# A change to a kernel

A Trainium2 kernel in Tile for eight cores. Each change is traced through the code before it is run; then its result is given, and at the end why.

## The inputs

From the reference program:

~~~python
D_MODEL = 1024
BATCH = 1
SEQ = 4096
DEPTH = 1
N_META = 16
LRU_WIDTH = 1024
LRU_HEADS = 8
LRU_BLOCK = LRU_WIDTH // LRU_HEADS
CONV_WIDTH = 4
LRU_C = 8.0
RET_HEADS = 8
RET_QK_DIM = 64
RET_V_DIM = 128
RET_QK_WIDTH = RET_HEADS * RET_QK_DIM
RET_WIDTH = RET_HEADS * RET_V_DIM
CHUNK = 128
ROPE_BASE = 10000.0
MIX_WIDTH = LRU_WIDTH + RET_WIDTH
SPLIT_SIZES = (LRU_WIDTH, LRU_WIDTH, RET_QK_WIDTH, RET_QK_WIDTH, RET_WIDTH, RET_WIDTH)
IN_WIDTH = sum(SPLIT_SIZES)
EPS = 1e-6
kernel_name = 'hymba_style_rglru_retention_hybrid'
_first_inputs = setup_float32
_narrow_inputs = setup_float32
~~~

The reference program's inputs, by name, type and shape, before any split over the cores:

~~~text
x: bfloat16 [1, 4096, 1024]
meta_tokens: bfloat16 [16, 1024]
norm_gain: bfloat16 [1, 1024]
w_in: bfloat16 [1, 1024, 5120]
conv_w: bfloat16 [1, 4, 1024]
conv_b: bfloat16 [1, 1024]
w_rg: bfloat16 [1, 8, 128, 128]
b_rg: bfloat16 [1, 1024]
w_ig: bfloat16 [1, 8, 128, 128]
b_ig: bfloat16 [1, 1024]
lru_lambda: bfloat16 [1, 1024]
ret_norm_gain: bfloat16 [1, 1024]
w_out: bfloat16 [1, 2048, 1024]
final_norm_gain: bfloat16 [1024]
~~~

## The kernel

This version passes the check below. Parts that the changes do not touch are left out, as marked.

~~~python
import numpy as np
import ml_dtypes
import concourse.bass as bass
import concourse.tile as tile
from concourse import mybir
from concourse.kernels.custom_comms.operand import get_peer_info
from concourse.libnrt import PhysicalAddress, logical_to_physical_core_id
F32 = mybir.dt.float32
BF = mybir.dt.bfloat16
ACT = mybir.ActivationFunctionType
ALU = mybir.AluOpType
GROUPS = [list(range(8))]
NT = 528
PRE = 16
EPS = 1e-6
SET_EXP = "exp_and_others"
SET_LN = "natural_log_exp_and_others"
SET_SQRT = "sqrt_and_others"
SET_SILU = "silu_and_others"
C_LX, C_LG, C_Q, C_K, C_V, C_RG = 0, 1024, 2048, 2560, 3072, 4096
def input_shard_spec():
    return {}
def _tables():
# ... lines 24 to 32 left out
    mask = np.where(i[None, None, None, :] >= i[:, None, None, None], kin[:, :, :, None], 0.0)
# ... lines 34 to 48 left out
    cf = np.zeros((8, 128, 251), np.float32)
    for r in range(8):
        w = np.zeros((128, 4, 7))
        for j in range(7):
            if j < r:
                w[:, :, j] = np.exp(512.0 * (r - j) * logg)[head_pj]
        cf[r, :, 0:32] = kdec.reshape(128, 32)
        cf[r, :, 32:60] = w.reshape(128, 28)
        m = (np.arange(7) < r).astype(np.float32)
        cf[r, :, 60:67] = m * (np.arange(7) > 0)
        cf[r, :, 67:74] = (1 - m) * (np.arange(7) > 0)
        cf[r, :, 74:81] = m
        f = 1.0 if r == 0 else 0.0
        cf[r, :, 81] = f
        cf[r, :, 82] = 1 - f
        dec = np.exp((271.0 - np.arange(16))[:, None] * logg[None, :]) / 8.0 * f
        cf[r, :16, 83:91] = dec
        cf[r, :, 91:123] = epsk.reshape(128, 32)
        cf[r, :, 123:251] = (p[:, None] // 8) == (p[None, :] // 8)
    wd = np.zeros((8, 128, 28, 128), np.float32)
    wd[:, np.arange(128), :, np.arange(128)] = cf[:, :, 32:60].transpose(1, 0, 2)
    return cb, cs, cf, wd.astype(ml_dtypes.bfloat16)
def _peer0(arm):
    base = arm.logical - arm.logical % 8
    return PhysicalAddress.from_phys(
        logical_to_physical_core_id(base, arm.node_id_4), node_id=arm.node_id_4
    )
def kernel(tc: tile.TileContext, ins: dict, outs: list) -> None:
    nc = tc.nc
    PE, DVE, SC, PL, SP = nc.tensor, nc.vector, nc.scalar, nc.gpsimd, nc.sync
# ... lines 79 to 83 left out
    d_wd = nc.inline_tensor(twd, name="tab_wd")
    d_cf = nc.inline_tensor(tf, name="tab_f")
    from contextlib import ExitStack
    with ExitStack() as es:
        cst = es.enter_context(tc.sbuf_pool(name="cst", bufs=1))
        wp = es.enter_context(tc.sbuf_pool(name="wp", bufs=6))
        big = es.enter_context(tc.sbuf_pool(name="big", bufs=1))
        drp = es.enter_context(tc.tile_pool(name="drp", bufs=1, space=bass.MemoryType.DRAM))
        ps1 = es.enter_context(ExitStack())
        psA = ps1.enter_context(tc.psum_pool(name="psA", bufs=2))
        psB = ps1.enter_context(tc.psum_pool(name="psB", bufs=4))
        pid = SP.partition_id()
        cb = cst.tile([128, 4096], BF, name="cb")
        ident = cst.tile([128, 128], BF, name="ident")
        maskb = cb[:].rearrange("p (n j a c) -> p n a j c", n=4, j=4, a=2)
        cs = cst.tile([128, 2, NT], BF, name="cs")
        cf = cst.tile([128, 251], F32, name="cf")
        kdec = cf[:, 0:32].rearrange("p (n h) -> p n h", n=4)
        wU = cf[:, 32:60]
        mA, nA, mH = cf[:, 60:67], cf[:, 67:74], cf[:, 74:81]
        flg, nflg = cf[:, 81:82], cf[:, 82:83]
        mdec = cf[:16, 83:91]
        rowsum = cf[:, 123:251]
        epsk = cf[:, 91:123].rearrange("p (n h) -> p n h", n=4)
        xs = big.tile([128, 4, 1024], BF, name="xs")
        fg = cst.tile([128, 1024], BF, name="fg")
        wd = big.tile([128, 28, 128], BF, name="wd")
        with tc.sbuf_pool(name="st", bufs=1) as st:
            warm = st.tile([128, 512], BF, name="warm")
            DVE.memset(warm[:], 0.0)
            wps = psB.tile([128, 512], F32, name="wps", tag="B")
            for n in range(16):
                PE.matmul(wps[:], warm[:, 0:128], warm[:], start=True, stop=True)
            vrowN = st.tile([8, 128], BF, name="vrowN")
            vrowA = st.tile([72, 128], BF, name="vrowA")
            xp = st.tile([128, 128], BF, name="xp")
            mt = st.tile([128, 128], BF, name="mt")
            def vload(eng, dst, nm):
                eng.dma_start(out=dst, in_=ins[nm][0, :].rearrange("(t c) -> t c", c=128))
            def load_x(eng, reg, c):
                eng.dma_start(out=xs[:, c, :], in_=x[0, bass.ds(reg * 512 + c * 128, 128), :])
            SC.dma_start(out=ident[:], in_=d_cb[:, 0:128])
            vload(SC, vrowN[:], "norm_gain")
            pid_a = SC.partition_id()
            load_x(SP, pid, 0)
            load_x(SC, pid_a, 2)
            load_x(SP, pid, 1)
            load_x(SC, pid_a, 3)
            SC.preload_act_table_set(SET_LN)
            SP.dma_start(
                out=xp[:],
                in_=x[0, bass.ds(((pid + 7) % 8) * 512 + 496, 16), :].rearrange("t (b c) -> (t b) c", c=128),
            )
            SP.dma_start(out=cf[:], in_=d_cf[bass.ds(pid, 1), :, :].rearrange("o p f -> p (o f)"))
            PL.dma_start(out=mt[:], in_=meta[:, :].rearrange("t (b c) -> (t b) c", c=128))
            PL.dma_start(out=vrowA[0:32, :], in_=ins["conv_w"][0].rearrange("k (t c) -> (k t) c", c=128))
            for n, nm in enumerate(["conv_b", "b_rg", "b_ig", "lru_lambda", "ret_norm_gain"]):
                vload(PL, vrowA[32 + n * 8 : 40 + n * 8, :], nm)
            PL.dma_start(out=fg[:], in_=ins["final_norm_gain"][:].unsqueeze(0).to_broadcast([128, 1024]))
            def load_w(col, name, parts=1):
                t = wp.tile([128, 8, 512], BF, name=name, tag="w")
                n = 512 // parts
                for b in range(parts):
                    SP.dma_start(
                        out=t[:, :, b * n : (b + 1) * n],
                        in_=w_in[0, :, col + b * n : col + (b + 1) * n].rearrange("(k p) c -> p k c", p=128),
                    )
                return t
            w_lx = [load_w(C_LX, "wlx0", 2)]
            w_k = load_w(C_K, "wk")
            wg = big.tile([128, 2, 8, 128], BF, name="wg")
            SP.dma_start(out=wg[:, 0], in_=ins["w_rg"][0].rearrange("h i j -> i h j"))
            SP.dma_start(out=wg[:, 1], in_=ins["w_ig"][0].rearrange("h i j -> i h j"))
            w_lx.append(load_w(C_LX + 512, "wlx1"))
            SP.dma_start(out=cs[:], in_=d_cs[bass.ds(pid, 1)].rearrange("o p a t -> p (o a) t"))
            w_v = [load_w(C_V + 512 * i, f"wv{i}") for i in range(2)]
            w_q = load_w(C_Q, "wq")
            SP.dma_start(out=cb[:], in_=d_cb[:, 128:4224])
            SP.dma_start(out=wd[:], in_=d_wd[bass.ds(pid, 1)].rearrange("o p i c -> p (o i) c"))
            w_lg = [load_w(C_LG + 512 * i, f"wlg{i}") for i in range(2)]
            w_rg = [load_w(C_RG + 512 * i, f"wrg{i}") for i in range(2)]
            w_o = []
            for e in range(2):
                for hf in range(2):
                    t = wp.tile([128, 8, 512], BF, name=f"wo{e}{hf}", tag="w")
                    SP.dma_start(
                        out=t[:],
                        in_=w_out[0, e * 1024 : (e + 1) * 1024, hf * 512 : (hf + 1) * 512].rearrange(
                            "(k p) c -> p k c", p=128
                        ),
                    )
                    w_o.append(t)
            vec = cst.tile([128, 10, 8], F32, name="vec")
            cw = [vec[:, n, :] for n in range(4)]
            convb, lam, rgain, gain = vec[:, 4, :], vec[:, 7, :], vec[:, 8, :], vec[:, 9, :]
            hb = cst.tile([128, 2, 8], F32, name="hb")
            uT = big.tile([128, 8, NT], BF, name="uT")
            xpre = st.tile([128, 128], BF, name="xpre")
            ss = st.tile([128, 5], F32, name="ss")
            rs = st.tile([128, 5], F32, name="rs")
            def sumsq(c, eng):
                src, w = (xs[:, c], 1024) if c < 4 else (xpre[:], 128)
                junk = st.tile([128, 1024], BF, name=f"junk{eng}")
                if eng == 0:
                    SC.activation(junk[:, 0:w], src, ACT.Square, accum_out=ss[:, c : c + 1])
                else:
                    DVE.scalar_tensor_tensor(
                        junk[:, 0:w], src, 1.0, src, ALU.mult, ALU.mult, accum_out=ss[:, c : c + 1]
                    )
            def rstd(c0, c1, src=None):
                SC.activation(
                    rs[:, c0:c1], ss[:, c0:c1] if src is None else src, ACT.Ln, scale=1.0 / 1024, bias=EPS
                )
                SC.activation(rs[:, c0:c1], rs[:, c0:c1], ACT.Exp, scale=-0.5)
            def warmup(n):
                for _ in range(n):
                    PE.matmul(wps[:], warm[:, 0:128], warm[:], start=True, stop=True)
            tps = {}
            def norm_x(c):
                xn = st.tile([128, 1024], BF, name="xn", tag="xn", bufs=2)
                DVE.tensor_scalar(xn[:], xs[:, c], rs[:, c : c + 1], None, ALU.mult)
                return xn
            def norm_t(c, xn, evac):
                tp = psB.tile([128, 8, 128], BF, name="tp", tag="B")
                for k in range(8):
                    PE.transpose(tp[:, k, :], xn[:, k * 128 : (k + 1) * 128], ident[:])
                if c < 3:
                    warmup(2)
                c0 = PRE + c * 128
                DVE.tensor_tensor(
                    uT[:, 0:5, c0 : c0 + 128],
                    tp[:, 0:5, :],
                    gain[:, 0:5].unsqueeze(2).to_broadcast([128, 5, 128]),
                    ALU.mult,
                )
                tps[c] = tp
                if evac:
                    norm_e(c)
            def norm_e(c):
                c0 = PRE + c * 128
                for k in range(5, 8):
                    SC.activation(uT[:, k, c0 : c0 + 128], tps[c][:, k, :], ACT.Copy, scale=gain[:, k : k + 1])
            order = tc.manual_schedule(engines={mybir.EngineType.Activation})
            order.__enter__()
            with tc.manual_schedule(engines={mybir.EngineType.DVE}):
                sumsq(0, 0)
                sumsq(1, 1)
                rstd(0, 2)
                vps = psB.tile([128, 80], BF, name="vps", tag="B")
                PE.transpose(vps[:, 0:8], vrowN[:], ident[:8, :8])
                xn0 = norm_x(0)
                xn1 = norm_x(1)
                DVE.tensor_copy(gain, vps[:, 0:8])
                norm_t(0, xn0, False)
                DVE.tensor_scalar(xpre[:], xp[:], nflg, None, ALU.mult)
                DVE.scalar_tensor_tensor(xpre[:], mt[:], flg, xpre[:], ALU.mult, ALU.add)
                sumsq(2, 0)
                sumsq(4, 0)
                rsp = psB.tile([128, 1], F32, name="rsp", tag="B")
                PE.matmul(rsp[:], rowsum, ss[:, 4:5], start=True, stop=True)
                norm_e(0)
                rstd(4, 5, rsp[:])
                norm_t(1, xn1, True)
                xnp = st.tile([128, 128], BF, name="xnp")
                DVE.tensor_scalar(xnp[:], xpre[:], rs[:, 4:5], None, ALU.mult)
                tpp = psB.tile([128, 128], BF, name="tpp", tag="B")
                PE.transpose(tpp[:], xnp[:], ident[:])
                sumsq(3, 1)
                DVE.tensor_tensor(
                    uT[:, :, 0:PRE],
                    tpp[:].rearrange("p (t b) -> p b t", b=8),
                    gain.unsqueeze(2).to_broadcast([128, 8, PRE]),
                    ALU.mult,
                )
                rstd(2, 4)
                xn2 = norm_x(2)
                xn3 = norm_x(3)
                norm_t(2, xn2, True)
                norm_t(3, xn3, True)
            if True:
                vps2 = psB.tile([128, 72], BF, name="vps2", tag="B")
                PE.transpose(vps2[:], vrowA[:], ident[:72, :72])
                DVE.tensor_copy(vec[:, 0:9, :].rearrange("p a t -> p (a t)"), vps2[:])
                DVE.tensor_scalar(hb[:], vec[:, 5:7, :], 0.5, None, ALU.mult)
                c4 = cst.tile([128, 8], F32, name="c4")
                nc4 = cst.tile([128, 8], F32, name="nc4")
                sp1 = st.tile([128, 4, 8], F32, name="sp1")
                al, e1, ln1, w1 = [sp1[:, n, :] for n in range(4)]
                DVE.tensor_scalar(al, lam, -1.0, None, ALU.mult)
                DVE.tensor_tensor(al, al, lam, ALU.max)
                SC.activation(e1, al, ACT.Exp, scale=-1.0)
                SC.activation(ln1, e1, ACT.Ln, bias=1.0)
                DVE.tensor_scalar(w1, e1, 1.0, -1.0, ALU.add, ALU.add)
                DVE.tensor_scalar(w1, w1, 1e-30, None, ALU.add)
                DVE.tensor_scalar(ln1, ln1, 1e-30, None, ALU.add)
                DVE.reciprocal(w1, w1)
                DVE.tensor_tensor(ln1, ln1, w1, ALU.mult)
                DVE.tensor_tensor(ln1, ln1, e1, ALU.mult)
                DVE.tensor_scalar(al, lam, -1.0, 0.0, ALU.mult, ALU.max)
                DVE.tensor_tensor(ln1, ln1, al, ALU.add)
                DVE.tensor_scalar(c4[:], ln1, 4.0, None, ALU.mult)
                DVE.tensor_scalar(nc4[:], ln1, -4.0, None, ALU.mult)
                SC.preload_act_table_set(SET_EXP)
        kT = big.tile([128, 4, NT], BF, name="kT")
        qT = big.tile([128, 4, 512], BF, name="qT")
        vv = [big.tile([128, 1024], BF, name=f"v{c}") for c in range(4)]
        vm = big.tile([16, 1024], BF, name="vm")
        kt = [big.tile([128, 512], BF, name=f"kt{c}") for c in range(4)]
        ktm = big.tile([16, 512], BF, name="ktm")
        Tc = [big.tile([128, 4, 128], BF, name=f"Tc{c}") for c in range(4)]
        Sall = big.tile([128, 8, 512], BF, name="Sall")
        Sloc = big.tile([128, 512], BF, name="Sloc")
        Ub = [big.tile([128, 4, 128], BF, name=f"Ub{c}") for c in range(4)]
        Lall = big.tile([128, 8, 16], F32, name="Lall")
        Lloc = big.tile([128, 8, 2], F32, name="Lloc")
        hin = big.tile([128, 8], F32, name="hin")
        h15 = big.tile([128, 8], F32, name="h15")
        lq = es.enter_context(tc.sbuf_pool(name="lq", bufs=1))
        a_all = lq.tile([128, 8, NT], F32, name="a_all", tag="at")
        a_t = [a_all[:, j, :] for j in range(8)]
        ti = [lq.tile([128, NT], BF, name=f"ti{j}") for j in range(8)]
        xc = [lq.tile([128, NT], BF, name=f"xc{j}") for j in range(8)]
        b2 = [lq.tile([128, NT], BF, name=f"b2{j}") for j in range(8)]
        hy = [t[:, 0:512] for t in xc]
        lg = [t[:, 0:512] for t in b2]
        with tc.sbuf_pool(name="lru", bufs=1) as lp:
            swp = lp.tile([128, 4, NT], BF, name="swp")
            sums = lp.tile([128, 8], F32, name="sums")
            spre = lp.tile([128, 8], F32, name="spre")
            def half2(t):
                return t.rearrange("p (a n) -> p a n", a=2)
            def proj2(w, j, a_outer=False):
                ps = psA.tile([128, 2, 512], F32, name="ps2", tag="A")
                ka = [(k, a) for k in range(8) for a in range(2)]
                if a_outer:
                    ka.sort(key=lambda t: t[1])
                for k, a in ka:
                    if True:
                        PE.matmul(
                            ps[:, a, 0:264],
                            w[:, k, j * 128 : (j + 1) * 128],
                            uT[:, k, a * 264 : (a + 1) * 264],
                            start=k == 0,
                            stop=k == 7,
                        )
                return ps[:, :, 0:264]
            def lru_front(j):
                ps = proj2(w_lx[j // 4], j % 4, j < 2)
                lx = lp.tile([128, 3 + NT], BF, name="lx", tag="lx", bufs=2)
                DVE.memset(lx[:, 0:3], 0.0)
                SC.activation(half2(lx[:, 3 : 3 + NT]), ps, ACT.Copy)
                cv = [lp.tile([128, NT], BF, name=f"cv{n}", bufs=2 if n == 3 else 1) for n in range(4)]
                DVE.tensor_scalar(cv[0][:], lx[:, 0:NT], cw[0][:, j : j + 1], None, ALU.mult)
                DVE.tensor_scalar(
                    cv[3][:], lx[:, 3 : 3 + NT], cw[3][:, j : j + 1], convb[:, j : j + 1], ALU.mult, ALU.add
                )
                for n in (2, 1):
                    DVE.tensor_scalar(cv[n][:], lx[:, n : n + NT], cw[n][:, j : j + 1], None, ALU.mult)
                DVE.tensor_tensor(cv[3][:], cv[3][:], cv[2][:], ALU.add)
                DVE.tensor_tensor(cv[1][:], cv[1][:], cv[0][:], ALU.add)
                DVE.tensor_tensor(xc[j][:], cv[3][:], cv[1][:], ALU.add)
            def lru_gates(j):
                gp = []
                for g in range(2):
                    ps = psA.tile([128, 2, 512], F32, name="ps2", tag="A")
# ... lines 349 to 357 left out
                tr = lp.tile([128, NT], F32, name="tr", tag="tr", bufs=2)
# ... lines 359 to 363 left out
                a2 = lp.tile([128, NT], F32, name="asq", tag="asq", bufs=2)
                PL.tensor_tensor(a2[:], a_t[j], a_t[j], ALU.mult)
                tl = lp.tile([128, NT], F32, name="tl", tag="tl", bufs=2)
# ... lines 367 to 370 left out
                PL.tensor_scalar(ti[j][:, 0:PRE], ti[j][:, 0:PRE], flg, None, ALU.mult)
            def rope(t, c0, n, j0):
                t = t[:, j0 : j0 + 2]
                sw = swp[:, j0 : j0 + 2, 0:n]
                for b in range(4):
                    s = b ^ 1
                    PL.dma_start(out=sw[b * 32 : b * 32 + 32], in_=t[s * 32 : s * 32 + 32])
                co = cs[:, 0:1, c0 : c0 + n].to_broadcast([128, 2, n])
                si = cs[:, 1:2, c0 : c0 + n].to_broadcast([128, 2, n])
                DVE.tensor_tensor(t, t, co, ALU.mult)
                DVE.tensor_tensor(sw, sw, si, ALU.mult)
                DVE.tensor_tensor(t, t, sw, ALU.add)
            def k_proj(j):
                ps = proj2(w_k, j)
                SC.activation(half2(kT[:, j, :]), ps, ACT.Copy)
            def v_proj(c):
                for a in range(2):
                    ps = psB.tile([128, 512], F32, name="psv1", tag="B")
                    for k in range(8):
                        PE.matmul(
                            ps[:],
                            uT[:, k, PRE + c * 128 : PRE + (c + 1) * 128],
                            w_v[a][:, k, :],
                            start=k == 0,
                            stop=k == 7,
                        )
                    SC.activation(vv[c][:, a * 512 : (a + 1) * 512], ps[:], ACT.Copy)
            def v_meta():
                psm = psB.tile([128, 8, 16], F32, name="psm", tag="B")
# ... lines 400 to 408 left out
                vmT = lp.tile([128, 8, 16], BF, name="vmT")
                DVE.tensor_copy(vmT[:], psm[:])
                psv = psB.tile([16, 8, 128], BF, name="psv", tag="B")
# ... lines 412 to 414 left out
            def k_tok(c):
                n = 128 if c < 4 else 16
                c0 = PRE + c * 128 if c < 4 else 0
                pk = psB.tile([128, 4, 128], BF, name="pk", tag="B")
# ... lines 419 to 428 left out
            def kv_step(c):
                if c == 0:
                    kvps.append(psB.tile([128, 4, 128], F32, name="pkv", tag="B"))
# ... lines 432 to 449 left out
            def q_proj(j):
                ps = psB.tile([128, 512], F32, name="psq", tag="B")
                for k in range(8):
                    PE.matmul(ps[:], w_q[:, k, j * 128 : (j + 1) * 128], uT[:, k, PRE:NT], start=k == 0, stop=k == 7)
                SC.activation(qT[:, j, :], ps[:], ACT.Copy)
            def u_state():
                ps = psB.tile([128, 4, 128], F32, name="pU", tag="B")
# ... lines 457 to 504 left out
            with tc.collective(replica_groups=GROUPS, shared_outs=[Sall[:]], sems=1) as cc:
                inc = cc.remote_dma_broadcast_einops(Sall[:], Sloc[:], remote_sem=cc.sems[0], repeat="R p f -> S p R f")
                cc.wait_inc(cc.sems[0], inc, acquire=[Sall[:]])
            q_proj(0)
            lru_gates(7)
# ... lines 510 to 514 left out
            for j in range(8):
                SC.activation(b2[j][:], b2[j][:], ACT.Sqrt, scale=0.25)
                DVE.tensor_tensor(ti[j][:], b2[j][:], ti[j][:], ALU.mult)
                hs = lp.tile([128, NT], F32, name="hs", tag="tl", bufs=2)
# ... lines 519 to 528 left out
            with tc.collective(replica_groups=GROUPS, shared_outs=[Lall[:]], sems=1) as cc:
                inc = cc.remote_dma_broadcast_einops(
                    Lall[:], Lloc[:].rearrange("p t a -> p (t a)"), remote_sem=cc.sems[0], repeat="R p f -> S p R f"
                )
                cc.wait_inc(cc.sems[0], inc, acquire=[Lall[:]])
        SC.preload_act_table_set(SET_SILU)
        def gate(t, w2, j):
            ps = psB.tile([128, 512], F32, name="psg", tag="B")
# ... lines 537 to 547 left out
        gath = [drp.tile([8, 128, 1024], BF, name=f"gath{c}") for c in range(2)]
        land = lq.tile([128, 8448], BF, name="land", tag="at")
        land3 = land[:, 0:8192].rearrange("p (r f) -> p r f", r=8)
        land2 = [wp.tile([128, 8, 512], BF, name=f"land2{a}", tag="w") for a in range(2)]
        with tc.sbuf_pool(name="op", bufs=2) as op:
            on_, yr, pss = {}, {}, {}
            rgt = op.tile([128, 8, 512], BF, name="rgt", bufs=1)
            rg = [rgt[:, j, :] for j in range(8)]
            def lru_tail():
                d0 = op.tile([128, 8, 7], F32, name="d0", bufs=1)
                d1 = op.tile([128, 8, 7], F32, name="d1", bufs=1)
                Lv = Lall[:, 0:7, :].rearrange("p r (t a) -> p t r a", a=2)
                def bc(v):
                    return v.unsqueeze(1).to_broadcast([128, 8, 7])
# ... lines 562 to 564 left out
                d2 = op.tile([128, 8, 7], F32, name="d2", bufs=1)
# ... lines 566 to 572 left out
                )
                DVE.tensor_tensor(hin[:], d2[:, :, 6], h15[:], ALU.add)
                for j in range(8):
                    DVE.tensor_tensor_scan(
                        hy[j], a_t[j][:, PRE:NT], ti[j][:, PRE:NT], hin[:, j : j + 1], ALU.mult, ALU.add
                    )
                    (DVE if j % 2 else PL).tensor_tensor(hy[j], hy[j], lg[j], ALU.mult)
            def att_s(c):
                pS = psA.tile([128, 2, 4, 128], F32, name="pS", tag="A")
                for h in range(8):
                    j, hh = h // 2, h % 2
                    PE.matmul(
                        pS[:, hh, j, :],
                        kT[hh * 64 : hh * 64 + 64, j, PRE + c * 128 : PRE + (c + 1) * 128],
                        qT[hh * 64 : hh * 64 + 64, j, c * 128 : (c + 1) * 128],
                        start=True,
                        stop=True,
                    )
                sm = op.tile([128, 2, 4, 128], BF, name="sm")
                for hh in range(2):
                    DVE.tensor_tensor(
                        sm[:, hh], pS[:, hh], maskb[:, c, hh], ALU.mult
                    )
                return sm
            def att_o(c, sm):
                pO = psA.tile([128, 2, 4, 128], F32, name="pO", tag="A")
                for h in range(8):
                    j, hh = h // 2, h % 2
                    PE.matmul(
                        pO[:, hh, j, :],
                        sm[:, hh, j, :],
                        vv[c][:, h * 128 : (h + 1) * 128],
                        start=j == 0,
                        stop=False,
                        skip_group_check=True,
                    )
                for h in range(8):
                    j, hh = h // 2, h % 2
                    PE.matmul(
                        pO[:, hh, j, :],
                        qT[hh * 64 : hh * 64 + 64, j, c * 128 : (c + 1) * 128],
                        Ub[c][hh * 64 : hh * 64 + 64, j, :],
                        start=False,
                        stop=True,
                        skip_group_check=True,
                    )
                bs = op.tile([128, 8, 6], F32, name="bs")
                mv = op.tile([128, 8, 2], F32, name="mv")
                rsd = op.tile([128, 2, 8], F32, name="rsd")
                for h in range(8):
                    DVE.bn_stats(bs[:, h, :], pO[:, h % 2, h // 2, :])
                for h in range(8):
                    DVE.bn_aggr(mv[:, h, :], bs[:, h, :])
                DVE.tensor_tensor(rsd[:, 0, :], mv[:, :, 1], epsk[:, c, :], ALU.add)
                SC.activation(rsd[:, 0, :], rsd[:, 0, :], ACT.Ln)
                SC.activation(rsd[:, 0, :], rsd[:, 0, :], ACT.Exp, scale=-0.5)
                DVE.scalar_tensor_tensor(rsd[:, 1, :], mv[:, :, 0], -1.0, rsd[:, 0, :], ALU.mult, ALU.mult)
                on = op.tile([128, 8, 128], BF, name="on")
                for h in range(8):
                    if h % 4:
                        SC.activation(
                            on[:, h, :],
                            pO[:, h % 2, h // 2, :],
                            ACT.Identity,
                            scale=rsd[:, 0, h : h + 1],
                            bias=rsd[:, 1, h : h + 1],
                        )
                    else:
                        DVE.tensor_scalar(
                            on[:, h, :],
                            pO[:, h % 2, h // 2, :],
                            rsd[:, 0, h : h + 1],
                            rsd[:, 1, h : h + 1],
                            ALU.mult,
                            ALU.add,
                        )
                on_[c] = on
            def att_t(c):
                pT = psB.tile([128, 8, 128], BF, name="pT", tag="B")
                for h in range(8):
                    PE.transpose(pT[:, h, :], on_[c][:, h, :], ident[:])
                y = op.tile([128, 8, 128], BF, name="yr")
                DVE.tensor_tensor(y[:], pT[:], rgt[:, :, c * 128 : (c + 1) * 128], ALU.mult)
                yr[c] = y
            def out_l(c):
                pss[c] = []
                for a in range(2):
                    ps = psB.tile([128, 512], F32, name="psO", tag="B")
                    for e in range(8):
                        PE.matmul(
                            ps[:], hy[e][:, c * 128 : (c + 1) * 128], w_o[a][:, e, :], start=e == 0, stop=False,
                            skip_group_check=True,
                        )
                    pss[c].append(ps)
            def out_r(c):
                hr = op.tile([128, 2, 512], F32, name="hr")
                hg = op.tile([128, 512], F32, name="hg", bufs=1)
                oo = op.tile([128, 512], BF, name="oo", bufs=1)
                sq = op.tile([128, 6], F32, name="sq")
                of = op.tile([128, 2, 512], BF, name="of")
                fg2 = fg[:].rearrange("p (a n) -> p a n", a=2)
                parts = [(0, 0, 512), (1, 0, 512)] if c < 3 else [(0, 0, 512), (1, 0, 256), (1, 256, 256)]
                for i, (a, n0, n) in enumerate(parts):
                    sl = slice(n0, n0 + n)
                    for e in range(8):
                        PE.matmul(
                            pss[c][a][:, sl], yr[c][:, e, :], w_o[2 + a][:, e, sl], start=False, stop=e == 7,
                            skip_group_check=True,
                        )
                    DVE.tensor_tensor(
                        hr[:, a, sl], pss[c][a][:, sl], xs[:, c, a * 512 + n0 : a * 512 + n0 + n], ALU.add
                    )
                    SC.activation(oo[:, sl], hr[:, a, sl], ACT.Square, accum_out=sq[:, i : i + 1])
                    if i == 0:
                        (PL if c < 3 else DVE).tensor_tensor(hg[:], hr[:, 0], fg2[:, 0], ALU.mult)
                    else:
                        DVE.tensor_tensor(sq[:, 3 + i : 4 + i], sq[:, i : i + 1], sq[:, 0:1] if i == 1 else sq[:, 4:5], ALU.add)
                tot = sq[:, 2 + len(parts) : 3 + len(parts)]
                SC.activation(sq[:, 3:4], tot, ACT.Ln, scale=1.0 / 1024, bias=EPS)
                SC.activation(sq[:, 3:4], sq[:, 3:4], ACT.Exp, scale=-0.5)
                DVE.scalar_tensor_tensor(of[:, 1], hr[:, 1], sq[:, 3:4], fg2[:, 1], ALU.mult, ALU.mult)
                SC.activation(of[:, 0], hg[:], ACT.Copy, scale=sq[:, 3:4])
                send(c, of)
            def send(c, of):
                rows = out[0].rearrange("(r n p) f -> r n p f", r=8, n=4)[:, c]
                full = of[:].rearrange("p a n -> p (a n)")
                if c < 2:
                    pieces = [(lambda r: gath[c][r], full, gath[c], rows[1:8], gath[c][1:8])]
                elif c == 2:
                    pieces = [
                        (
                            (lambda r, a=a: land2[a][:, r, :]),
                            of[:, a],
                            land2[a],
                            rows[1:8, :, a * 512 : (a + 1) * 512].rearrange("r p f -> p r f"),
                            land2[a][:, 1:8, :],
                        )
                        for a in range(2)
                    ]
                else:
                    pieces = [
                        ((lambda r: land3[:, r, :]), full, land, rows[1:8].rearrange("r p f -> p r f"), land3[:, 1:8, :])
                    ]
                for arm in tc.SwitchCoreId([mybir.EngineType.Pool, mybir.EngineType.SP], n=256):
                    rank = arm.logical % 8
                    if rank:
                        peer = get_peer_info(arm.pa, _peer0(arm))
                        for dst, src, _, _, _ in pieces:
                            cc[0].remote_dma(
                                dst(rank),
                                src,
                                remote_sem=cc[0].sems[c],
                                pid=peer.peer_pid,
                                routing_id=peer.peer_routing_id,
                                dma_engine_mask=_first8(peer.peer_dma_mask),
                            )
                    else:
                        lands = [t[:] for _, _, t, _, _ in pieces]
                        cc[0].wait_entry_barrier(synchronizes=lands)
                        cc[0].wait_inc(cc[0].sems[c], 7 * 8 * len(pieces), acquire=lands)
                        SP.dma_start(out=rows[0], in_=full)
                        for _, _, _, dst, src in pieces:
                            SP.dma_start(out=dst, in_=src)
            cc = [None]
            def exchange(outs_):
                ctx = tc.collective(replica_groups=GROUPS, shared_outs=outs_, sems=4)
                cc[0] = ctx.__enter__()
                return ctx
            sm = {}
            for j in range(8):
                gate(lg, w_lg, j)
            u_state()
            lru_tail()
            for j in range(4):
                gate(rg, w_rg, j)
            sm[0] = att_s(0)
            gate(rg, w_rg, 4)
            gate(rg, w_rg, 5)
            gate(rg, w_rg, 6)
            gate(rg, w_rg, 7)
            SC.preload_act_table_set(SET_LN)
            att_o(0, sm[0])
            sm[1] = att_s(1)
            out_l(0)
            att_o(1, sm[1])
            att_t(0)
            ctx = exchange([g[:] for g in gath] + [land2[0][:], land2[1][:], land[:]])
            out_r(0)
            sm[2] = att_s(2)
            out_l(1)
            att_o(2, sm[2])
            att_t(1)
            out_r(1)
            sm[3] = att_s(3)
            out_l(2)
            att_o(3, sm[3])
            att_t(2)
            out_r(2)
            out_l(3)
            att_t(3)
            out_r(3)
            ctx.__exit__(None, None, None)
            order.__exit__(None, None, None)
def _first8(mask):
    bits = [b for b in range(16) if mask >> b & 1][-8:]
    return sum(1 << b for b in bits)
~~~

## The check

Each version is built for the chip and then run in the instruction-level simulator with its race detector on. The run must end, and the outputs must be finite and agree with the reference within bounds. A version can fail by a data race, a semaphore race, a deadlock, NaN or inf, wrong values, a read of memory that it has not written, or a refusal by the build. The simulator fills memory that was never written with NaN and refuses most reads of bytes that still belong to an earlier tile. Tile gives a tile its slot at its first write; tiles of one tag take their slots in the order in which the code first writes them, while other ready work may be reordered; a deadlock over slots is found when the kernel is built.

## Change 1, to the kernel above

~~~diff
--- before.py
+++ after.py
@@ -130,24 +130,27 @@
             load_x(SP, pid, 1)
             load_x(SC, pid_a, 3)
             SC.preload_act_table_set(SET_LN)
+            SP.dma_start(out=cf[:], in_=d_cf[bass.ds(pid, 1), :, :].rearrange("o p f -> p (o f)"))
             SP.dma_start(
                 out=xp[:],
                 in_=x[0, bass.ds(((pid + 7) % 8) * 512 + 496, 16), :].rearrange("t (b c) -> (t b) c", c=128),
             )
-            SP.dma_start(out=cf[:], in_=d_cf[bass.ds(pid, 1), :, :].rearrange("o p f -> p (o f)"))
             PL.dma_start(out=mt[:], in_=meta[:, :].rearrange("t (b c) -> (t b) c", c=128))
             PL.dma_start(out=vrowA[0:32, :], in_=ins["conv_w"][0].rearrange("k (t c) -> (k t) c", c=128))
             for n, nm in enumerate(["conv_b", "b_rg", "b_ig", "lru_lambda", "ret_norm_gain"]):
                 vload(PL, vrowA[32 + n * 8 : 40 + n * 8, :], nm)
             PL.dma_start(out=fg[:], in_=ins["final_norm_gain"][:].unsqueeze(0).to_broadcast([128, 1024]))
-            def load_w(col, name, parts=1):
-                t = wp.tile([128, 8, 512], BF, name=name, tag="w")
+            def put_w(t, col, parts=1):
                 n = 512 // parts
                 for b in range(parts):
                     SP.dma_start(
                         out=t[:, :, b * n : (b + 1) * n],
                         in_=w_in[0, :, col + b * n : col + (b + 1) * n].rearrange("(k p) c -> p k c", p=128),
                     )
+            def load_w(col, name, parts=1, hold=False):
+                t = wp.tile([128, 8, 512], BF, name=name, tag="w")
+                if not hold:
+                    put_w(t, col, parts)
                 return t
             w_lx = [load_w(C_LX, "wlx0", 2)]
             w_k = load_w(C_K, "wk")
@@ -157,10 +160,12 @@
             w_lx.append(load_w(C_LX + 512, "wlx1"))
             SP.dma_start(out=cs[:], in_=d_cs[bass.ds(pid, 1)].rearrange("o p a t -> p (o a) t"))
             w_v = [load_w(C_V + 512 * i, f"wv{i}") for i in range(2)]
-            w_q = load_w(C_Q, "wq")
+            w_q = load_w(C_Q, "wq", hold=True)
+            w_lg = [load_w(C_LG, "wlg0")]
+            put_w(w_q, C_Q)
             SP.dma_start(out=cb[:], in_=d_cb[:, 128:4224])
             SP.dma_start(out=wd[:], in_=d_wd[bass.ds(pid, 1)].rearrange("o p i c -> p (o i) c"))
-            w_lg = [load_w(C_LG + 512 * i, f"wlg{i}") for i in range(2)]
+            w_lg.append(load_w(C_LG + 512, "wlg1"))
             w_rg = [load_w(C_RG + 512 * i, f"wrg{i}") for i in range(2)]
             w_o = []
             for e in range(2):
@@ -198,31 +203,25 @@
             def warmup(n):
                 for _ in range(n):
                     PE.matmul(wps[:], warm[:, 0:128], warm[:], start=True, stop=True)
-            tps = {}
             def norm_x(c):
                 xn = st.tile([128, 1024], BF, name="xn", tag="xn", bufs=2)
                 DVE.tensor_scalar(xn[:], xs[:, c], rs[:, c : c + 1], None, ALU.mult)
                 return xn
-            def norm_t(c, xn, evac):
+            def norm_t(c, xn, nk):
                 tp = psB.tile([128, 8, 128], BF, name="tp", tag="B")
                 for k in range(8):
                     PE.transpose(tp[:, k, :], xn[:, k * 128 : (k + 1) * 128], ident[:])
-                if c < 3:
-                    warmup(2)
+                if c == 0:
+                    warmup(1)
                 c0 = PRE + c * 128
                 DVE.tensor_tensor(
-                    uT[:, 0:5, c0 : c0 + 128],
-                    tp[:, 0:5, :],
-                    gain[:, 0:5].unsqueeze(2).to_broadcast([128, 5, 128]),
+                    uT[:, 0:nk, c0 : c0 + 128],
+                    tp[:, 0:nk, :],
+                    gain[:, 0:nk].unsqueeze(2).to_broadcast([128, nk, 128]),
                     ALU.mult,
                 )
-                tps[c] = tp
-                if evac:
-                    norm_e(c)
-            def norm_e(c):
-                c0 = PRE + c * 128
-                for k in range(5, 8):
-                    SC.activation(uT[:, k, c0 : c0 + 128], tps[c][:, k, :], ACT.Copy, scale=gain[:, k : k + 1])
+                for k in range(nk, 8):
+                    SC.activation(uT[:, k, c0 : c0 + 128], tp[:, k, :], ACT.Copy, scale=gain[:, k : k + 1])
             order = tc.manual_schedule(engines={mybir.EngineType.Activation})
             order.__enter__()
             with tc.manual_schedule(engines={mybir.EngineType.DVE}):
@@ -234,21 +233,20 @@
                 xn0 = norm_x(0)
                 xn1 = norm_x(1)
                 DVE.tensor_copy(gain, vps[:, 0:8])
-                norm_t(0, xn0, False)
                 DVE.tensor_scalar(xpre[:], xp[:], nflg, None, ALU.mult)
                 DVE.scalar_tensor_tensor(xpre[:], mt[:], flg, xpre[:], ALU.mult, ALU.add)
                 sumsq(2, 0)
                 sumsq(4, 0)
+                norm_t(0, xn0, 8)
+                xnp = st.tile([128, 128], BF, name="xnp")
+                tpp = psB.tile([128, 128], BF, name="tpp", tag="B")
                 rsp = psB.tile([128, 1], F32, name="rsp", tag="B")
                 PE.matmul(rsp[:], rowsum, ss[:, 4:5], start=True, stop=True)
-                norm_e(0)
                 rstd(4, 5, rsp[:])
-                norm_t(1, xn1, True)
-                xnp = st.tile([128, 128], BF, name="xnp")
                 DVE.tensor_scalar(xnp[:], xpre[:], rs[:, 4:5], None, ALU.mult)
-                tpp = psB.tile([128, 128], BF, name="tpp", tag="B")
+                norm_t(1, xn1, 8)
                 PE.transpose(tpp[:], xnp[:], ident[:])
-                sumsq(3, 1)
+                sumsq(3, 0)
                 DVE.tensor_tensor(
                     uT[:, :, 0:PRE],
                     tpp[:].rearrange("p (t b) -> p b t", b=8),
@@ -258,8 +256,8 @@
                 rstd(2, 4)
                 xn2 = norm_x(2)
                 xn3 = norm_x(3)
-                norm_t(2, xn2, True)
-                norm_t(3, xn3, True)
+                norm_t(2, xn2, 5)
+                norm_t(3, xn3, 5)
             if True:
                 vps2 = psB.tile([128, 72], BF, name="vps2", tag="B")
                 PE.transpose(vps2[:], vrowA[:], ident[:72, :72])
@@ -654,13 +652,17 @@
                 y = op.tile([128, 8, 128], BF, name="yr")
                 DVE.tensor_tensor(y[:], pT[:], rgt[:, :, c * 128 : (c + 1) * 128], ALU.mult)
                 yr[c] = y
-            def out_l(c):
-                pss[c] = []
-                for a in range(2):
-                    ps = psB.tile([128, 512], F32, name="psO", tag="B")
+            def out_l(c, a):
+                pss.setdefault(c, [])
+                for n0, n in [(0, 512)] if c < 3 or a == 0 else [(0, 256), (256, 256)]:
+                    ps = psB.tile([128, n], F32, name="psO", tag="B")
                     for e in range(8):
                         PE.matmul(
-                            ps[:], hy[e][:, c * 128 : (c + 1) * 128], w_o[a][:, e, :], start=e == 0, stop=False,
+                            ps[:],
+                            hy[e][:, c * 128 : (c + 1) * 128],
+                            w_o[a][:, e, n0 : n0 + n],
+                            start=e == 0,
+                            stop=False,
                             skip_group_check=True,
                         )
                     pss[c].append(ps)
@@ -676,11 +678,11 @@
                     sl = slice(n0, n0 + n)
                     for e in range(8):
                         PE.matmul(
-                            pss[c][a][:, sl], yr[c][:, e, :], w_o[2 + a][:, e, sl], start=False, stop=e == 7,
+                            pss[c][i][:], yr[c][:, e, :], w_o[2 + a][:, e, sl], start=False, stop=e == 7,
                             skip_group_check=True,
                         )
                     DVE.tensor_tensor(
-                        hr[:, a, sl], pss[c][a][:, sl], xs[:, c, a * 512 + n0 : a * 512 + n0 + n], ALU.add
+                        hr[:, a, sl], pss[c][i][:], xs[:, c, a * 512 + n0 : a * 512 + n0 + n], ALU.add
                     )
                     SC.activation(oo[:, sl], hr[:, a, sl], ACT.Square, accum_out=sq[:, i : i + 1])
                     if i == 0:
@@ -696,46 +698,61 @@
             def send(c, of):
                 rows = out[0].rearrange("(r n p) f -> r n p f", r=8, n=4)[:, c]
                 full = of[:].rearrange("p a n -> p (a n)")
+                engs = {r: 8 if r < 4 else 4 for r in range(1, 8)}
+                every = tuple(range(1, 8))
                 if c < 2:
-                    pieces = [(lambda r: gath[c][r], full, gath[c], rows[1:8], gath[c][1:8])]
+                    pieces = [(every, c, (lambda r: gath[c][r]), full, gath[c], lambda a, b: (rows[a:b], gath[c][a:b]))]
                 elif c == 2:
                     pieces = [
                         (
+                            every,
+                            2 + a,
                             (lambda r, a=a: land2[a][:, r, :]),
                             of[:, a],
                             land2[a],
-                            rows[1:8, :, a * 512 : (a + 1) * 512].rearrange("r p f -> p r f"),
-                            land2[a][:, 1:8, :],
+                            lambda s, e, a=a: (
+                                rows[s:e, :, a * 512 : (a + 1) * 512].rearrange("r p f -> p r f"),
+                                land2[a][:, s:e, :],
+                            ),
                         )
                         for a in range(2)
                     ]
                 else:
                     pieces = [
-                        ((lambda r: land3[:, r, :]), full, land, rows[1:8].rearrange("r p f -> p r f"), land3[:, 1:8, :])
+                        (
+                            g,
+                            4 + i,
+                            (lambda r: land3[:, r, :]),
+                            full,
+                            land,
+                            lambda s, e: (rows[s:e].rearrange("r p f -> p r f"), land3[:, s:e, :]),
+                        )
+                        for i, g in enumerate(((1, 2, 3), (4, 5, 6, 7)))
                     ]
                 for arm in tc.SwitchCoreId([mybir.EngineType.Pool, mybir.EngineType.SP], n=256):
                     rank = arm.logical % 8
                     if rank:
                         peer = get_peer_info(arm.pa, _peer0(arm))
-                        for dst, src, _, _, _ in pieces:
-                            cc[0].remote_dma(
-                                dst(rank),
-                                src,
-                                remote_sem=cc[0].sems[c],
-                                pid=peer.peer_pid,
-                                routing_id=peer.peer_routing_id,
-                                dma_engine_mask=_first8(peer.peer_dma_mask),
-                            )
+                        for group, sem, dst, src, _, _ in pieces:
+                            if rank in group:
+                                cc[0].remote_dma(
+                                    dst(rank),
+                                    src,
+                                    remote_sem=cc[0].sems[sem],
+                                    pid=peer.peer_pid,
+                                    routing_id=peer.peer_routing_id,
+                                    dma_engine_mask=_engines(rank, peer.peer_dma_mask),
+                                )
                     else:
-                        lands = [t[:] for _, _, t, _, _ in pieces]
-                        cc[0].wait_entry_barrier(synchronizes=lands)
-                        cc[0].wait_inc(cc[0].sems[c], 7 * 8 * len(pieces), acquire=lands)
+                        cc[0].wait_entry_barrier(synchronizes=[t[:] for _, _, _, _, t, _ in pieces])
                         SP.dma_start(out=rows[0], in_=full)
-                        for _, _, _, dst, src in pieces:
+                        for group, sem, _, _, t, mv in pieces:
+                            cc[0].wait_inc(cc[0].sems[sem], sum(engs[r] for r in group), acquire=[t[:]])
+                            dst, src = mv(group[0], group[-1] + 1)
                             SP.dma_start(out=dst, in_=src)
             cc = [None]
             def exchange(outs_):
-                ctx = tc.collective(replica_groups=GROUPS, shared_outs=outs_, sems=4)
+                ctx = tc.collective(replica_groups=GROUPS, shared_outs=outs_, sems=6)
                 cc[0] = ctx.__enter__()
                 return ctx
             sm = {}
@@ -753,26 +770,29 @@
             SC.preload_act_table_set(SET_LN)
             att_o(0, sm[0])
             sm[1] = att_s(1)
-            out_l(0)
+            out_l(0, 0)
+            out_l(0, 1)
+            att_t(0)
             att_o(1, sm[1])
-            att_t(0)
             ctx = exchange([g[:] for g in gath] + [land2[0][:], land2[1][:], land[:]])
             out_r(0)
-            sm[2] = att_s(2)
-            out_l(1)
-            att_o(2, sm[2])
-            att_t(1)
-            out_r(1)
-            sm[3] = att_s(3)
-            out_l(2)
-            att_o(3, sm[3])
-            att_t(2)
-            out_r(2)
-            out_l(3)
+            for c in (1, 2):
+                sm[c + 1] = att_s(c + 1)
+                out_l(c, 0)
+                att_t(c)
+                out_l(c, 1)
+                att_o(c + 1, sm[c + 1])
+                out_r(c)
+            out_l(3, 0)
             att_t(3)
+            out_l(3, 1)
             out_r(3)
             ctx.__exit__(None, None, None)
             order.__exit__(None, None, None)
-def _first8(mask):
-    bits = [b for b in range(16) if mask >> b & 1][-8:]
-    return sum(1 << b for b in bits)
+def _engines(rank, mask):
+    bits = [b for b in range(16) if mask >> b & 1]
+    if rank < 4:
+        want = bits[:8] if rank % 2 == 0 else bits[-8:]
+    else:
+        want = bits[:4] if rank % 2 == 0 else bits[-4:]
+    return sum(1 << b for b in want)
~~~

### Trace

1. Hunks in order.
 - `cf` load moves ahead of `xp` on SP.
 - `load_w` splits into `put_w` plus a `hold` flag.
 - `w_q` is created held, `wlg0` is loaded before it, and `wlg1` comes after `wd` (tag "w", 6 slots).
 - `norm_t` takes `nk` (DVE share of the eight k slices); `norm_e` and `tps` go; warmups shrink.
 - The DVE/ACT prologue is reordered: `norm_t(0)` later, `tpp` created earlier, `sumsq(3)` on ACT (tag "B").
 - `out_l(c, a)` makes one half; for c=3, a=1 it makes two 256-column tiles; `out_r` indexes `pss[c][i]`.
 - `send`: pieces carry group and semaphore, counts change, `sems=6`, and `_engines` replaces `_first8`.
 - The tail is reordered into a loop.

2. Weight slots. First writes now run wlx0, wk, wlx1, wv0, wv1, wlg0: six slots filled. `put_w(w_q, C_Q)` is the seventh write and needs a release, say that of wlx0. Can SP stall there for ever? wlx0's readers are `w_lx[j // 4]` for j=0..3, which need uT, PSUM tag "A" and `cw`; those come from xs, `xp`, `cf` and Pool's vrowA loads, all issued ahead of the stalled load or on other queues. Behind the stall waits wlg1. `cb` after the split is only `maskb`, used in `att_s`; `ident` is a separate tile loaded on ACT.

3. Does anything read `w_q` before wlx0 is done? The printed `q_proj(0)` stands after the Sall collective, beside `lru_gates(7)`. The call list in lines 457 to 504 is left out, so the exact place of `lru_front` is unseen; nothing printed places a `q_proj` before fronts 0 to 3.

4. Later weights: wlg1, wrg0, wrg1, wo00 can follow wk, wlx1, wv0, wv1; wo01 can follow wq or wlg0; the remaining two wo tiles follow the other gate weights. The two `land2` tiles can then follow wrg0 and wrg1, whose readers are the `gate(rg, ...)` calls ahead of `exchange`. Live at the end: four wo plus two land2, exactly 6. The chain advances.

5. Prologue PSUM, tag "B", 4 slots. `tpp` is created before `rsp`, but its slot comes with its first write, `PE.transpose(tpp[:], ...)`. First-write order is wps, vps, tp0, rsp, tp1, tpp, tp2, tp3, vps2. tp1 needs a release: vps goes after `DVE.tensor_copy(gain, ...)`, and wps after the single `warmup(1)` in `norm_t(0)`. tpp takes the other. tp2 can follow tp0 (read by DVE alone with nk=8), tp3 can follow rsp (read by the Ln). No slot waits on a later tile.

6. Could the fixed DVE and ACT orders cross? DVE: xpre, uT for c=0, xnp, uT for c=1, uT prefix, xn2. ACT: sumsq(2), sumsq(4), rstd(4), sumsq(3), rstd(2,4). xnp waits for rstd(4), which waits for the rsp matmul, which waits for sumsq(4), which waits for xpre, earlier on DVE. xn2 waits for rstd(2,4), whose ss[:, 2:4] are both written by ACT earlier. xn2 also needs xn0's slot, free after tp0's transposes. The graph has no cycle. `rowsum` comes from `cf`, now loaded sooner.

7. Coverage of uT. c=0,1: `uT[:, 0:8]` by DVE with `gain[:, 0:8]` broadcast to [128, 8, 128]; `range(8, 8)` is empty. c=2,3: five by DVE, k=5,6,7 by ACT. The prefix columns come from tpp. All 528 columns are written. In c=2,3 DVE and ACT both read one tp bank, which the Trainium skill's PSUM page calls a collision when simultaneous; Tile orders any same-bank pair of two engines inside a tensor.

8. `out_l`/`out_r`. c<3: `pss[c]` has two tiles and i=0,1 equal a. c=3: calls (3,0) and (3,1) append 512, 256, 256; parts are (0,0,512), (1,0,256), (1,256,256), so i=2 takes the third tile, [128, 256], matching `w_o[3][:, e, 256:512]` and `hr[:, 1, 256:512]`. Does `start=e == 0` of the third tile clear the second's bits? The PSUM page says a first matmul clears the bits of its whole bank; PSUM tiles are padded to a bank, so each sits alone. Sum columns: i=1 writes sq[4], i=2 writes sq[5]=sq[2]+sq[4], and `tot` is sq[5].

9. Tail slots. In c=1: psO, pT, psO, three live. In c=3: psO, pT, psO, psO make four, exactly the pool; pT is freed by the DVE multiply, and out_r(2)'s tiles precede. `att_t(c)` reads `on_[c]`: on_[0] and on_[1] exist before the loop; c=1 makes on_[2], c=2 makes on_[3]. Tag "A" alternates pS and pO in two slots, each pS released by the `sm` multiply. ACT's order keeps att_o(c+1) ahead of out_r(c), and nothing in att_o(c+1) needs out_r(c).

10. Semaphore counts. The old code waited 7*8=56 with eight engines per sender, and 112 for two pieces on one semaphore: one increment per engine. Now ranks 1 to 3 pick 8 bits and ranks 4 to 7 pick 4. For c=0,1 and each c=2 half the wait is 24+16=40. For c=3, sems[4] gets 3*8=24 and sems[5] gets 4*4=16, matching `sum(engs[r] for r in group)`. Every wait asks the full count, so no partial set can meet it; this fits the DMA page's rule that only the full increment means landed. Indices 0, 1, 2, 3, 4, 5 stay within `sems=6`, none shared between chunks.

11. Can the mask yield fewer bits? The old slice needed at least 8 for its count, so slices of 8 and 4 are full. How `remote_dma` splits over four engines is not printed; 128 rows divide by both.

12. c=3 reads `land3[:, 1:4, :]` after sems[4] while ranks 4 to 7 may still write rows 4:8. Is that a race? The row ranges are disjoint (`r=8` blocks of 1024 columns), and rows 4:8 are read only after sems[5]. The second `acquire=[land[:]]` orders at worst behind the first read, which completes by itself. The entry barrier lists land twice; the builder's treatment is not shown, and repeating an operand adds no ordering hazard.

13. `rows[0]` copy now stands before the waits: it reads rank 0's own `of`, written by `out_r`, and writes `rows[0]`, apart from rows 1:8. `mv(1, 8)` reproduces the old slices; (1,4) and (4,8) partition them. The lambdas bind `a=a`, and `rows` is local to each send call.

14. Weighing: slots, order, shapes and counts all close. The riskiest new access is the early read of half of `land` during remote writes to the other half, closed by `sum(engs[r] for r in group)` and disjoint row slices. Remaining doubt lies in the hidden call order around `w_q` and in remote DMAs on four engines. The forecast is a pass.

Verdict before the run: it passes the check (chance of passing: 82 in 100).

### Result

The version passed the check.

## Why change 1 passed

A near version failed with a semaphore race:

~~~text
concourse.bass_interp.WorkerRaceCondition: Worker process crashed during simulation: 1 (exit code 1)
[cut]
~~~

From that version to this one:

~~~diff
--- before.py
+++ after.py
@@ -707,5 +707,5 @@
                         (
                             every,
-                            2,
+                            2 + a,
                             (lambda r, a=a: land2[a][:, r, :]),
                             of[:, a],
@@ -722,5 +722,5 @@
                         (
                             g,
-                            3 + i,
+                            4 + i,
                             (lambda r: land3[:, r, :]),
                             full,
@@ -753,5 +753,5 @@
             cc = [None]
             def exchange(outs_):
-                ctx = tc.collective(replica_groups=GROUPS, shared_outs=outs_, sems=5)
+                ctx = tc.collective(replica_groups=GROUPS, shared_outs=outs_, sems=6)
                 cc[0] = ctx.__enter__()
                 return ctx
~~~

The easiest place to break was the change to chunk 2's waits. The kernel before the change announced one count for both halves, `7 * 8 * len(pieces)`, or 112, and acquired both lands together. The new loop announces each half alone: `sum(engs[r] for r in group)` is 3*8 + 4*4 = 40, acquiring only that half's `land2[a]`.

In the near version both halves used semaphore 2. Up to 80 increments then went to one semaphore, and any 40, some from half 1, could meet the wait guarding half 0. `wait_inc` itself only declares the count; what waits for it is the SP copy that reads the acquired `land2[0]`, and that copy could start before all of half 0 had landed. The run reported `WorkerRaceCondition`; the text is cut and names no pair of events. The lines that differ change only which semaphore each transfer uses and how many are declared, and in the near version the two halves of chunk 2 are the only waits that share one. The race detector reports a remote increment that the wait did not count when it is ordered neither after the wait nor after the increments that the wait counted, and half 1's increments were such increments for half 0's wait. The Trainium skill's DMA page gives the same hazard for two DMAs in flight on one semaphore.

`2 + a` gives the halves semaphores 2 and 3. Chunk 3 must then move to `4 + i`, since `3 + i` would share semaphore 3 with half 1, and indices up to 5 need `sems=6`. Chunk 3's groups get 24 and 16 increments, each on its own semaphore. In the kernel before the change, the single wait for the whole 112 was the protection.

The trace in hindsight. The forecast was right. Step 10 decided it: indices 0 to 5 and counts 40, 24 and 16 recount correctly. It checked sharing "between chunks" and gave the full count as the reason; it did not say that the two halves of one chunk must also be apart, which is what the near version shows. Step 14 named the `land` split as riskiest, though the near version differs in the semaphore indices. Step 3 rested on the left-out calls in part, and step 11 left the split over four engines open; the pass settles both for the simulator, and a chip was not run.

To carry over. When one wait covering several transfers is split into a wait per transfer, check that each wait has its own semaphore if its transfers can be in flight together with another wait's, and that the indices after it shift and the declared number grows to match.
